# A change to a kernel

A Trainium2 kernel in Tile. Each change is traced through the code before it is run; then its result is given, and at the end why.

## The inputs

From the reference program:

~~~python
D_MODEL = 2048
BATCH = 1
SEQ = 256
DEPTH = 1
HEAD_DIM = 128
ATTN_GROUPS = ((128, 1), (512, 4), (2048, 16))
HEADS_PER_GROUP = 4
N_ATTN_HEADS = HEADS_PER_GROUP * len(ATTN_GROUPS)
ATTN_WIDTH = N_ATTN_HEADS * HEAD_DIM
ATTN_OUT_WIDTH = HEADS_PER_GROUP * HEAD_DIM
ROPE_THETA = 10000.0
POOL_WINDOWS = (2, 4, 8, 16)
POOL_GROUP_DIM = D_MODEL // 8
POOL_WIDTH = len(POOL_WINDOWS) * POOL_GROUP_DIM
N_MEM = 256
MEM_HEADS = 4
MEM_HEAD_DIM = D_MODEL // 8
MEM_WIDTH = MEM_HEADS * MEM_HEAD_DIM
N_BRANCHES = 3
IN_COLS = POOL_WIDTH + 3 * ATTN_WIDTH + MEM_WIDTH + N_BRANCHES * D_MODEL
D_FF = 5632
EPS = 1e-6
NEG = -1e30
kernel_name = "hybrid_gated_pool_dilated_mem_encoder"
_drawn_inputs = setup_inputs
def setup_inputs(seed: int = 0) -> dict:
    key = jax.random.key(seed)
    ks = iter(jax.random.split(key, 32))
    L = DEPTH
    def w(shape, fan_in):
        return jax.random.normal(next(ks), shape, jnp.float32) * fan_in ** -0.5
    def gain(shape):
        return 1.0 + 0.02 * jax.random.normal(next(ks), shape, jnp.float32)
    return {
        "x": jax.random.normal(next(ks), (BATCH, SEQ, D_MODEL), jnp.float32),
        "mem": jax.random.normal(next(ks), (BATCH, N_MEM, D_MODEL), jnp.float32),
        "positions": jnp.broadcast_to(jnp.arange(SEQ, dtype=jnp.int32), (BATCH, SEQ)),
        "ffn1_norm": gain((L, D_MODEL)),
        "ffn1_w_gate": w((L, D_MODEL, D_FF), D_MODEL),
        "ffn1_w_up": w((L, D_MODEL, D_FF), D_MODEL),
        "ffn1_w_down": w((L, D_FF, D_MODEL), D_FF),
        "mix_norm": gain((L, D_MODEL)),
        "w_in": w((L, D_MODEL, IN_COLS), D_MODEL),
        "b_gate": 0.01 * jax.random.normal(next(ks), (L, N_BRANCHES * D_MODEL), jnp.float32),
        "pool_w": w((L, len(POOL_WINDOWS), POOL_GROUP_DIM, POOL_GROUP_DIM), POOL_GROUP_DIM),
        "pool_scale": gain((L, POOL_WIDTH)),
        "mem_norm": gain((L, D_MODEL)),
        "w_mem_kv": w((L, D_MODEL, 2 * MEM_WIDTH), D_MODEL),
        "w_up_pool": w((L, POOL_WIDTH, D_MODEL), POOL_WIDTH),
        "w_up_attn": w((L, ATTN_OUT_WIDTH, D_MODEL), ATTN_OUT_WIDTH),
        "w_up_mem": w((L, MEM_WIDTH, D_MODEL), MEM_WIDTH),
        "w_out": w((L, D_MODEL, D_MODEL), D_MODEL),
        "ffn2_norm": gain((L, D_MODEL)),
        "ffn2_w_gate": w((L, D_MODEL, D_FF), D_MODEL),
        "ffn2_w_up": w((L, D_MODEL, D_FF), D_MODEL),
        "ffn2_w_down": w((L, D_FF, D_MODEL), D_FF),
        "final_norm": gain((D_MODEL,)),
    }
def setup_inputs(seed=0):
    import zlib
    import numpy as np
    out = dict(_drawn_inputs(seed))
    spreads = {}
    factors = {'ffn1_norm': 6.409,
     'mix_norm': 5.801,
     'b_gate': 35.837,
     'pool_scale': 20.088,
     'mem_norm': 35.058,
     'ffn2_norm': 25.261,
     'final_norm': 21.102}
    for name, (base, spread) in spreads.items():
        noise = np.random.default_rng([zlib.crc32(name.encode()), seed]).standard_normal(out[name].shape)
        drawn = base * np.exp(spread * noise) if base else spread * noise
        out[name] = __import__('jax').numpy.asarray(drawn.astype(out[name].dtype))
    for name, factor in factors.items():
        out[name] = (out[name] * factor).astype(out[name].dtype)
    return out
~~~

## The kernel

This version passes the check below. Parts that the changes do not touch are left out, as marked.

~~~python
from contextlib import ExitStack
import numpy as np
import concourse.bass as bass
import concourse.tile as tile
from concourse import mybir
from concourse._compat import with_exitstack
F32 = mybir.dt.float32
F32R = mybir.dt.float32r
BF16 = mybir.dt.bfloat16
I32 = mybir.dt.int32
AF = mybir.ActivationFunctionType
ALU = mybir.AluOpType
AX = mybir.AxisListType
P = 128
S = 256
T = S // P
D = 2048
KB = D // P
DFF = 5632
CW = 512
NCH = D // CW
EPS = 1e-6
NEG = -1e30
HEADS = 4
GROUPS = ((128, 1), (512, 4), (2048, 16))
WINDOWS = (2, 4, 8, 16)
POOLW = 1024
ATTNW = 1536
MEMW = 1024
C_Q = POOLW
C_K = C_Q + ATTNW
C_V = C_K + ATTNW
C_M = C_V + ATTNW
C_G = C_M + MEMW
# ... lines 35 to 42 stand in the diff
        314159265358979323846264338327950288419716939937510582097494459230781640628620899,
        10 ** 80,
    )
    rest = 1 / (2 * pi)
    parts = []
    for bits in (14, 26, 38, 50, 62):
        n = int(rest * 2 ** bits)
        parts.append(float(n) / 2.0 ** bits)
        rest -= Fraction(n, 2 ** bits)
    return parts
@with_exitstack
def tile_encoder_layer(ctx: ExitStack, tc: tile.TileContext, a: dict, out: bass.AP):
    nc = tc.nc
    sb = ctx.enter_context(tc.tile_pool(name="sb", bufs=1))
    ps = ctx.enter_context(tc.tile_pool(name="ps", bufs=1, space=bass.MemoryType.PSUM))
    count = [0]
    def nm(s):
# ... lines 60 to 66 stand in the diff
        return sb.tile(shape, dtype, tag="tmp", bufs=4, name=nm(name))
    def half_tmp(shape, dtype, name):
# ... lines 69 to 78 stand in the diff
            nc.vector.tensor_sub(lo, src, hi.bitcast(F32))
# ... lines 80 to 102 stand in the diff
        later.extend((f, soon) for f in work)
    def pop(ticks):
        due = max([k + 1 for k, (_, soon) in enumerate(later) if soon], default=0)
        n = max(-(-due // ticks), -(-len(later) // SPREAD))
        for _ in range(min(n, len(later))):
            later.pop(0)[0]()
# ... lines 109 to 120 stand in the diff
            order += [[(kb + k, t) for t in range(T)] for k in range(4)]
        if last:
            tail = sum(order[-6:], [])
            order = order[:-6] + [[x for x in tail if x[1] == t] for t in range(T)]
        W = {}
# ... lines 126 to 165 stand in the diff
        def piece(i):
            for j in range(4):
                nc.vector.transpose(to[32 * j : 32 * j + 32, :, :, i], frm[32 * i : 32 * i + 32, :, :, j])
        return [lambda i=i: piece(i) for i in range(4)]
    def transposed(src, gain=None):
        L = lslot()
        pending.add(id(L))
        y = tmp([P, 4, S], "turned")
        def split_piece(half):
            r = slice(2 * half, 2 * half + 2)
            if gain is None:
                split(L[:, 0, r], L[:, 1, r], y[:, r])
            else:
                for j in range(2 * half, 2 * half + 2):
                    split(L[:, 0, j], L[:, 1, j], y[:, j], gain[:, j : j + 1])
            if half:
                pending.discard(id(L))
        queue(*turn_pieces(y, src))
# ... lines 184 to 190 stand in the diff
    def rstd_of(ssq, nt=T, r=None):
        if r is None:
            r = rstd_tile(nt)
        v, q = small([P, nt]), small([P, nt])
        nc.vector.reduce_sum(v, ssq, axis=AX.X)
        nc.vector.tensor_scalar(v, v, 1.0 / D, EPS, op0=ALU.mult, op1=ALU.add)
        nc.scalar.activation(q, v, AF.Sqrt)
        nc.vector.reciprocal(r, q)
        nc.vector.tensor_mul(q, r, r)
        nc.vector.tensor_mul(q, q, v)
        nc.vector.tensor_scalar(q, q, -0.5, 1.5, op0=ALU.mult, op1=ALU.add)
        nc.vector.tensor_mul(r, r, q)
        return r
    def late_rstd(ssq):
        r = rstd_tile()
        queue(lambda: rstd_of(ssq, r=r))
# ... lines 207 to 271 stand in the diff
        freq = tmp([P, H], "freq")
        pos_i = sb.tile([P, T], I32, name="pos_i")
        pos = small([P, T], "pos")
        work = slot([P, 14, T * H], F32, "angle")
        hi_r = slot([P, T * H], F32R, "hi_r")
        whole = slot([P, 10, T * H], F32, "whole")
# ... lines 278 to 284 stand in the diff
            nc.vector.tensor_copy(pos, pos_i)
            for t in range(T):
                nc.vector.tensor_scalar(ang[:, t * H : (t + 1) * H], freq, pos[:, t : t + 1], None, op0=ALU.mult)
            nc.vector.tensor_copy(hi_r, ang)
            nc.vector.tensor_copy(hi, hi_r.bitcast(F32))
            nc.vector.tensor_sub(lo, ang, hi)
            for i, part in enumerate(turn_parts()):
                nc.vector.tensor_scalar(work[:, i], lo, part, None, op0=ALU.mult)
                nc.vector.tensor_scalar(work[:, 5 + i], hi, part, None, op0=ALU.mult)
        def within(m):
            nc.vector.tensor_scalar(whole, prod, m, -m, op0=ALU.add, op1=ALU.add)
            nc.vector.tensor_sub(prod, prod, whole)
        def wrap(x):
            nc.vector.tensor_scalar(whole[:, 0], x, ROUND, -ROUND, op0=ALU.add, op1=ALU.add)
            nc.vector.tensor_sub(x, x, whole[:, 0])
        def total():
            nc.vector.tensor_add(acc, work[:, 4], work[:, 9])
            wrap(acc)
            for i in (3, 8, 2, 7, 1, 6, 0, 5):
                nc.vector.tensor_add(acc, acc, work[:, i])
                wrap(acc)
        def tables():
            quarter = ang
            nc.vector.tensor_scalar_add(quarter, acc, 0.25)
            wrap(quarter)
            scale = float(np.float32(2 * np.pi))
            for t in range(T):
                c, s = quarter[:, t * H : (t + 1) * H], acc[:, t * H : (t + 1) * H]
                nc.scalar.activation(rope[:, t, 0, :H], c, AF.Sin, scale=scale)
                nc.scalar.activation(rope[:, t, 0, H:], c, AF.Sin, scale=scale)
                nc.scalar.activation(rope[:, t, 1, :H], s, AF.Sin, scale=-scale)
                nc.scalar.activation(rope[:, t, 1, H:], s, AF.Sin, scale=scale)
        return [load, angles, lambda: within(ROUND_FAR), lambda: within(ROUND), total, tables]
    mem_lhs_in = []
    mem_rstd = []
    def mem_pieces():
        ssq = ssq_tile()
        def squares(t):
            mt = slot([P, D], F32, "mem")
            nc.sync.dma_start(out=mt, in_=a["mem"][t * P : (t + 1) * P, :])
            for n in range(NCH):
                sumsq(ssq, t, n, mt[:, n * CW : (n + 1) * CW])
            if t == T - 1:
                mem_rstd.append(rstd_of(ssq))
        def operand(n):
            L = lslot()
            for f in chunk_lhs(L, a["memT"], n, g_mem):
# ... lines 332 to 347 stand in the diff
        src = X[:, :, n * CW : (n + 1) * CW]
# ... lines 349 to 355 stand in the diff
    )
    rstd2 = late_rstd(ssq2)
    def scaled_copy(dst, acc, r):
        def copy(t):
            nc.scalar.activation(dst[:, t], acc[t], AF.Copy, scale=r[:, t : t + 1])
        queue(*(lambda t=t: copy(t) for t in range(T)), soon=True)
    def scaled_split(dst, acc, r):
        def part(t):
            split(dst[:, 0, t], dst[:, 1, t], acc[t], r[:, t : t + 1])
        queue(*(lambda t=t: part(t) for t in range(T)), soon=True)
    w_in = a["w_in"]
    mem_lhs = [lslot() for _ in range(2)]
    THREE = ((1, 0), (0, 0), (0, 1))
    def mem_head(qT, kT, v, h):
        state = {}
        def scores():
            b = bank([P, T, S])
# ... lines 373 to 381 left out
            scale = 256 ** -0.5
            nc.vector.reduce_max(mx, b, axis=AX.X)
            nc.vector.tensor_scalar(mx, mx, -scale, None, op0=ALU.mult)
            p = half_tmp([P, T, S], F32, "pm")
            for t in range(T):
                nc.scalar.activation(
                    p[:, t], b[:, t], AF.Exp, bias=mx[:, t : t + 1], scale=scale, accum_out=den[:, t : t + 1]
                )
            nc.vector.reciprocal(den, den)
            for t in range(T):
                nc.vector.tensor_scalar(p[:, t], p[:, t], den[:, t : t + 1], None, op0=ALU.mult)
            state["p"] = p
        def turn(i):
            if i == 0:
                state["y"] = half_tmp([P, 2, S], F32, "pmT")
                state["turn"] = turn_pieces(state["y"], state["p"])
            state["turn"][i]()
        def values(L):
            y = state["y"]
            pT = tmp([P, 2, 2, S], "pTs", F32R)
            split(pT[:, 0], pT[:, 1], y)
            b = bank([P, 2, S])
# ... lines 404 to 412 left out
            split(L[:, 0, j : j + 2], L[:, 1, j : j + 2], b)
        return scores, turn, values
    for n in range(2):
        acc = gemm(mem_lhs_in, a["w_mem_kv"], 0, n * CW)
        s = tmp([P, T, CW], "km")
        scaled_copy(s, acc, mem_rstd[0])
        kT = transposed(s)
        acc = gemm(mem_lhs_in, a["w_mem_kv"], 0, MEMW + n * CW)
        v = slot([P, 2, T, CW], F32R, "vm")
        scaled_split(v, acc, mem_rstd[0])
        acc = gemm(lhs_mix, w_in, 0, C_M + n * CW)
        s = tmp([P, T, CW], "qm")
        scaled_copy(s, acc, rstd2)
        qT = transposed(s)
        pending.add(id(mem_lhs[n]))
        heads = [mem_head(qT, kT, v, h) for h in range(2)]
        turns = [[lambda i=i, turn=turn: turn(i) for i in range(4)] for _, turn, _ in heads]
        values = [lambda values=values, n=n: values(mem_lhs[n]) for _, _, values in heads]
        queue(heads[0][0])
        queue(*turns[0])
        queue(heads[1][0], values[0])
        queue(*turns[1])
        queue(values[1])
        queue(lambda n=n: pending.discard(id(mem_lhs[n])))
    band = slot([P, 4, T, S], F32R, "band")
    band_f = slot([P, 4, T, S], F32, "band_f")
    nc.sync.dma_start(out=band_f, in_=a["band"])
    def convert_band(g):
        nc.scalar.activation(band[:, g : g + 2], band_f[:, g : g + 2], AF.Copy)
    queue(*(lambda g=g: convert_band(g) for g in (0, 2)))
    pool_lhs = [lslot(), lslot()]
    def pooling(n, u):
        inv = tmp([P, 2, S], "inv")
        nc.sync.dma_start(out=inv, in_=a["inv_count"][:, 2 * n : 2 * n + 2, :])
        pw_f = tmp([P, 4, S], "pool_w")
# ... lines 448 to 450 left out
        pw = lslot()
        split(pw[:, 0], pw[:, 1], pw_f)
        pooled = lslot()
        for g in range(2):
            b = bank([P, 2, S])
            for cb in range(2):
                c = (2 * g + cb) * P
                for kb in range(T):
                    for part in (1, 0):
                        nc.tensor.matmul(
                            b[:, cb], u[:, part, kb, c : c + P], band[:, 2 * n + g, kb],
                            start=kb == 0 and part == 1, stop=kb == T - 1 and part == 0,
                        )
            m = tmp([P, 2, S], "mean")
            nc.vector.tensor_mul(m, b, inv[:, g].unsqueeze(1).to_broadcast([P, 2, S]))
            r = slice(2 * g, 2 * g + 2)
            split(pooled[:, 0, r], pooled[:, 1, r], m)
        L = pool_lhs[n]
        for g in range(2):
            b = bank([P, 2, S])
            for db in range(2):
                for cb in range(2):
                    j = 2 * g + cb
                    c = slice(db * P, (db + 1) * P)
# ... lines 475 to 479 left out
            for db in range(2):
                j = 2 * g + db
                s = pool_scale[:, 4 * n + j : 4 * n + j + 1]
                split(L[:, 0, j], L[:, 1, j], b[:, db], s)
    for n in range(2):
        pending.add(id(pool_lhs[n]))
        acc = gemm(lhs_mix, w_in, 0, n * CW)
        u = slot([P, 2, T, CW], F32R, "u")
        scaled_split(u, acc, rstd2)
        queue(lambda n=n, u=u: pooling(n, u))
        queue(lambda n=n: pending.discard(id(pool_lhs[n])))
    merged = [slot([P, T, 2 * CW], F32, "merged") for _ in range(2)]
# ... lines 492 to 498 stand in the diff
        acc = gemm(lhs_mix, w_in, 0, C_G + i * D + n * CW)
        g = tmp([P, T, CW], "gate")
        def gate(t, acc=acc):
            nc.vector.scalar_tensor_tensor(
                g[:, t], acc[t], rstd2[:, t : t + 1], bg, op0=ALU.mult, op1=ALU.add
            )
            nc.scalar.activation(g[:, t], g[:, t], AF.Sigmoid)
        queue(*(lambda t=t: gate(t) for t in range(T)), soon=True)
        if beside is not None:
            queue(beside)
        y = gemm(lhs, w_up, 0, n * CW)
        m = merged_chunk(n)
        def merge(t):
            if first:
                nc.vector.tensor_mul(m[:, t], y[t], g[:, t])
            else:
                nc.vector.tensor_mul(g[:, t], y[t], g[:, t])
                nc.vector.tensor_add(m[:, t], m[:, t], g[:, t])
        queue(*(lambda t=t: merge(t) for t in range(T)), soon=True)
    for n in range(NCH):
        gated(0, n, pool_lhs, a["w_up_pool"], True)
    def scale_rope():
        for t in range(T):
            nc.vector.tensor_scalar(rope[:, t], rope[:, t], rstd2[:, t : t + 1], None, op0=ALU.mult)
# ... lines 523 to 529 stand in the diff
            r = tmp([P, T, CW], "rot")
            s = tmp([P, T, CW], "swap")
            def rotate(t, acc=acc, r=r, s=s):
                src = acc[t].rearrange("p (h d) -> p h d", h=HEADS)
                rt = r[:, t].rearrange("p (h d) -> p h d", h=HEADS)
                st = s[:, t].rearrange("p (h d) -> p h d", h=HEADS)
                cos, sin = rope[:, t, 0], rope[:, t, 1]
                nc.vector.tensor_mul(rt, src, cos.unsqueeze(1).to_broadcast([P, HEADS, P]))
                nc.vector.tensor_mul(
                    st[:, :, :H], src[:, :, H:], sin[:, :H].unsqueeze(1).to_broadcast([P, HEADS, H])
                )
                nc.vector.tensor_mul(
                    st[:, :, H:], src[:, :, :H], sin[:, H:].unsqueeze(1).to_broadcast([P, HEADS, H])
                )
                nc.vector.tensor_add(r[:, t], r[:, t], s[:, t])
            queue(*(lambda t=t, f=rotate: f(t) for t in range(T)), soon=True)
            queue(*turn_pieces(qkT[g][:, sel], r))
        acc = gemm(lhs_mix, w_in, 0, C_V + g * CW)
        scaled_copy(values[g], acc, rstd2)
    attn_lhs = [lslot()]
    def scores(h, state):
        p = tmp([P, T, 2 * S], "p")
        for t in range(T):
            b = bank([P, 2 * S])
            blk = slice(t * P, (t + 1) * P)
            nc.tensor.matmul(b[:, :S], qkT[0][:, 0, h, blk], qkT[0][:, 1, h], start=True, stop=True)
            for g in (1, 2):
                c = S + (g - 1) * P
# ... lines 558 to 560 left out
            nc.vector.tensor_add(p[:, t], b, mask[:, t])
        mx, den = small([P, T]), small([P, T])
        scale = 128 ** -0.5
        nc.vector.reduce_max(mx, p, axis=AX.X)
        nc.vector.tensor_scalar(mx, mx, -scale, None, op0=ALU.mult)
        for t in range(T):
            nc.scalar.activation(
                p[:, t], p[:, t], AF.Exp, bias=mx[:, t : t + 1], scale=scale, accum_out=den[:, t : t + 1]
            )
        nc.vector.reciprocal(den, den)
        for t in range(T):
            nc.vector.tensor_scalar(p[:, t], p[:, t], den[:, t : t + 1], None, op0=ALU.mult)
        state["pT"] = tmp([P, 4, S], "pT")
        state["turn"] = turn_pieces(state["pT"], p)
    def mix_values(h, pT):
        b = bank([P, S])
        cols = slice(h * P, (h + 1) * P)
        for mb in range(T):
            nc.tensor.matmul(b, values[0][:, mb, cols], pT[:, mb], start=mb == 0, stop=False)
        for g in (1, 2):
            for t in range(T):
                blk = slice(t * P, (t + 1) * P)
                nc.tensor.matmul(
                    b[:, blk], values[g][:, t, cols], pT[:, 1 + g, blk], start=False, stop=g == 2 and t == T - 1
                )
        split(attn_lhs[0][:, 0, h], attn_lhs[0][:, 1, h], b)
    for n in range(NCH):
        state = {}
        queue(lambda h=n, state=state: scores(h, state))
        queue(*(lambda i=i, state=state: state["turn"][i]() for i in range(4)))
        gated(2, n, mem_lhs, a["w_up_mem"], False, lambda h=n, state=state: mix_values(h, state["pT"]))
    pending.add(id(attn_lhs[0]))
    queue(lambda: pending.discard(id(attn_lhs[0])))
    merged_lhs = []
# ... lines 595 to 601 stand in the diff
        xs = X[:, :, n * CW : (n + 1) * CW]
        def residual(t, n=n, acc=acc, xs=xs):
# ... lines 604 to 618 stand in the diff
            nc.scalar.activation(one, ssq4[:, 0, :1], AF.Sqrt)
        if n == NCH - 1:
            r = rstd_of(ssq4[:, t : t + 1], 1)
            rows = slice(t * P, (t + 1) * P)
            for c0, c1, c2 in ((0, 640, 1024), (1024, 1664, 2048)):
                nc.vector.tensor_scalar(XG[t][:, c0:c1], XG[t][:, c0:c1], r, None, op0=ALU.mult)
                nc.scalar.activation(XG[t][:, c1:c2], XG[t][:, c1:c2], AF.Copy, scale=r)
                (nc.scalar if c0 else nc.sync).dma_start(out=out[rows, c0:c2], in_=XG[t][:, c0:c2])
    ffn(lhs3, [rstd3], a["ffn2_w_gate"], a["ffn2_w_up"], a["ffn2_w_down"], after2)
    flush()
_MATRICES = [
    "ffn1_w_gate", "ffn1_w_up", "ffn1_w_down", "w_in", "w_mem_kv",
    "w_up_pool", "w_up_attn", "w_up_mem", "w_out", "ffn2_w_gate", "ffn2_w_up", "ffn2_w_down",
]
def _token_order():
    r = np.arange(16).reshape(4, 4).T.reshape(-1)
    return (r[:, None] + 16 * np.arange(S // 16)).reshape(-1)
def _constants():
    i = _token_order()
    blocks = i.reshape(T, P)
    near = np.abs(blocks[:, :, None] - i) <= GROUPS[0][0] // 2
    apart = blocks[:, :, None] - blocks[:, None, :]
    keep = np.concatenate([near] + [apart % dil == 0 for _, dil in GROUPS[1:]], axis=2)
    mask = np.where(keep, 0.0, NEG).astype(np.float32).transpose(1, 0, 2)
    bands, counts = [], []
    for w in WINDOWS:
        lo, hi = np.clip(i - w // 2, 0, S), np.clip(i + w // 2 + 1, 0, S)
        inside = (i[:, None] >= lo) & (i[:, None] < hi)
        bands.append(inside - (hi - lo) * np.eye(S))
        counts.append(hi - lo)
    band = np.stack(bands).astype(np.float32).reshape(4, T, P, S).transpose(2, 0, 1, 3)
    inv = np.float32(1) / np.stack(counts).astype(np.float32)
    freq = np.float32(10000.0) ** (-np.arange(64, dtype=np.float32) / np.float32(64))
    return {
        "mask": mask,
        "band": band,
        "inv_count": np.broadcast_to(inv, (P, 4, S)),
        "freq": np.broadcast_to(freq.astype(np.float32), (P, 64)),
    }
def kernel(**inputs):
    import concourse.bacc as _bacc
    from concourse.bass_utils import run_bass_kernel_spmd as _run
    i = {k: np.asarray(v) for k, v in inputs.items()}
    order = _token_order()
    x = i["x"][0][order]
    def columns(v):
        return v.reshape(-1, P).T
    def blocks(v):
        return v.reshape(S, KB, P).transpose(2, 1, 0)
    def tiles(w):
        k, n = w.shape
        w = w.reshape(k // CW, 4, P, n // CW, CW).transpose(3, 0, 2, 1, 4)
        return w.reshape(n // CW, k // CW, P, 4 * CW)
    arrays = {
        "x": x,
        "xT": blocks(x),
        "mem": i["mem"][0],
        "memT": blocks(i["mem"][0]),
        "positions": i["positions"][0][order].reshape(T, P).T,
# ... lines 678 to 680 left out
        "final_norm": i["final_norm"].reshape(1, D),
    }
    for k in _MATRICES:
        arrays[k] = tiles(i[k][0])
# ... lines 685 to 687 left out
    arrays = {f"in_{k}": np.ascontiguousarray(v) for k, v in arrays.items()}
    nc = _bacc.Bacc("TRN2", target_bir_lowering=False, num_devices=1)
    args = {
        k[3:]: nc.dram_tensor(k, v.shape, mybir.dt.from_np(v.dtype), kind="ExternalInput").ap()
        for k, v in arrays.items()
    }
    out = nc.dram_tensor("out", (S, D), F32, kind="ExternalOutput").ap()
# ... lines 695 to 700 left out
~~~

## The check

Each version is built for the chip and then run in the instruction-level simulator with its race detector on. The run must end, and the outputs must be finite and agree with the reference within bounds. A version can fail by a data race, a semaphore race, a deadlock, NaN or inf, wrong values, a read of memory that it has not written, or a refusal by the build. The simulator fills memory that was never written with NaN and refuses most reads of bytes that still belong to an earlier tile. Tile gives a tile its slot at its first write; tiles of one tag take their slots in the order in which the code first writes them, while other ready work may be reordered; a deadlock over slots is found when the kernel is built.

## Change 1, to the kernel above

~~~diff
--- before.py
+++ after.py
@@ -35,8 +35,11 @@
 ROUND = 1.5 * 2.0 ** 23
 ROUND_FAR = 1.5 * 2.0 ** 33
 WARM = 9
-SPREAD = 16
-QUARTERS = {1: (0,), 2: (1,), 3: (2, 3)}
+SPREAD = 32
+SEVEN = (0, 2, 5)
+OPENING = (1, 0, 3, 2, 4, 5, 6, 7)
+QUARTERS = {3: (0,), 2: (1,), 4: (2,), 5: (3,)}
+PARTS = ((0, 2), (2, 5), (5, 8), (8, 11))
 def turn_parts():
     from fractions import Fraction
     pi = Fraction(
@@ -60,7 +63,7 @@
         count[0] += 1
         return f"{s}{count[0]}"
     def slot(shape, dtype=F32, name="slot"):
-        return sb.tile(shape, dtype, tag="slot", bufs=13, name=nm(name))
+        return sb.tile(shape, dtype, tag="slot", bufs=14, name=nm(name))
     def lslot():
         return slot([P, 2, 4, S], F32R, "lhs")
     def tmp(shape, name="tmp", dtype=F32):
@@ -69,10 +72,15 @@
         return sb.tile(shape, dtype, tag="half", bufs=2, name=nm(name))
     def small(shape, name="sm"):
         return sb.tile(shape, F32, tag="small", bufs=10, name=nm(name))
-    def acc_tile():
-        return ps.tile([P, T, CW], F32, tag="acc", bufs=2, name=nm("acc"))
-    def bank(shape):
-        return ps.tile(shape, F32, tag="bank", bufs=4, name=nm("bank"))
+    def psum(i, shape, name="bank"):
+        return ps.tile(shape, F32, tag=f"p{i}", bufs=1, name=nm(name))
+    turn = {"acc": 0, "bank": 0}
+    def acc_banks(sets=((0, 1), (2, 3))):
+        turn["acc"] += 1
+        return [psum(i, [P, CW], "acc") for i in sets[turn["acc"] % len(sets)]]
+    def bank(shape, among=(4, 5, 6, 7)):
+        turn["bank"] += 1
+        return psum(among[turn["bank"] % len(among)], shape)
     def split(hi, lo, src, scale=None):
         if scale is None:
             nc.scalar.activation(hi, src, AF.Copy)
@@ -80,23 +88,44 @@
         else:
             nc.scalar.activation(hi, src, AF.Copy, scale=scale)
             nc.vector.scalar_tensor_tensor(lo, src, scale, hi.bitcast(F32), op0=ALU.mult, op1=ALU.subtract)
-    def weights(w, row, col, piece=4, beside=()):
+    def operands():
+        return [sb.tile([P, 4, CW], F32R, tag=tag, bufs=2, name=nm(tag)) for tag in ("wh", "wl")]
+    def weights(w, row, col):
         wf = sb.tile([P, 4, CW], F32, tag="wf", bufs=3, name=nm("wf"))
-        block = w[col // CW, row // CW].rearrange("p (k c) -> p k c", k=4)
+        nc.sync.dma_start(out=wf, in_=w[col // CW, row // CW].rearrange("p (k c) -> p k c", k=4))
+        wh, wl = operands()
+        for r in (slice(0, 2), slice(2, 4)):
+            split(wh[:, r], wl[:, r], wf[:, r])
+        return wh, wl
+    def pair_weights(w, cols, j, seven, piece=2, beside=()):
+        wf = sb.tile([P, 4, CW], F32, tag="wf", bufs=3, name=nm("wf"))
         beside = list(beside)
-        halves = [
-            [sb.tile([P, 2, CW], F32R, tag=tag, bufs=4, name=nm(tag)) for tag in ("wh", "wl")] for _ in range(2)
-        ]
-        for k in range(0, 4, piece):
-            if beside:
-                beside.pop(0)()
-            nc.sync.dma_start(out=wf[:, k : k + piece], in_=block[:, k : k + piece])
-            step = min(piece, 2)
-            for j in range(k, k + piece, step):
-                wh, wl = halves[j // 2]
-                r = slice(j % 2, j % 2 + step)
-                split(wh[:, r], wl[:, r], wf[:, j : j + step])
-        return halves
+        wh, wl = operands()
+        raw = 3 if seven else 4
+        for n in range(2):
+            block = w[n][cols[n] // CW, j // 2].rearrange("p (k c) -> p k c", k=4)
+            for k in range(0, 2, piece):
+                if beside:
+                    beside.pop(0)()
+                r = slice(2 * n + k, 2 * n + k + piece)
+                nc.sync.dma_start(out=wf[:, r], in_=block[:, 2 * (j % 2) + k : 2 * (j % 2) + k + piece])
+                if piece < 2:
+                    split(wh[:, r], wl[:, r], wf[:, r])
+        if not seven:
+            if piece == 2:
+                for r in (slice(0, 2), slice(2, 4)):
+                    split(wh[:, r], wl[:, r], wf[:, r])
+            return wh, wl
+        sums = slot([P, 4, CW], F32, "sums")
+        nc.vector.tensor_add(sums[:, 0:2], wf[:, 1:3], wf[:, 3:4].to_broadcast([P, 2, CW]))
+        nc.vector.tensor_add(sums[:, 2], sums[:, 0], wf[:, 2])
+        nc.vector.tensor_add(sums[:, 3], sums[:, 2], wf[:, 0])
+        th, tl = slot([P, 4, CW], F32R, "sumsh"), slot([P, 4, CW], F32R, "sumsl")
+        for r in (slice(0, 2), slice(2, 4)):
+            nc.scalar.activation(th[:, r], sums[:, r], AF.Copy)
+        nc.vector.tensor_sub(tl, sums, th.bitcast(F32))
+        split(wh[:, :3], wl[:, :3], wf[:, :3])
+        return wh, wl, th, tl
     later = []
     pending = set()
     def queue(*work, soon=False):
@@ -109,12 +138,8 @@
     def flush():
         while later:
             later.pop(0)[0]()
-    def gemm(lhs, w, row, col, before=None, piece=None, last=False):
-        if last:
-            parts = [bank([P, CW]) for _ in range(T)]
-        else:
-            acc = acc_tile()
-            parts = [acc[:, t] for t in range(T)]
+    def gemm(lhs, w, row, col, last=False, sets=((0, 1), (2, 3))):
+        parts = acc_banks(sets)
         n = 4 * len(lhs)
         order = []
         for kb in range(0, n, 4):
@@ -126,40 +151,176 @@
         for pairs in order:
             for kb, t in pairs:
                 if kb // 4 not in W:
-                    beside = before(kb // 4) if before is not None else ()
-                    W[kb // 4] = weights(w, row + kb * P, col, piece(kb // 4) if piece else 4, beside or ())
+                    W[kb // 4] = weights(w, row + kb * P, col)
                 L = lhs[kb // 4]
                 if t == 0 and kb % 4 == 0 and id(L) in pending:
                     flush()
-                if t == 0 and kb % 2 == 0 and kb:
-                    pop((n - kb) // 2)
-                wh, wl = W[kb // 4][kb // 2 % 2]
-                hi = L[:, 0, kb % 4, t * P : (t + 1) * P]
-                lo = L[:, 1, kb % 4, t * P : (t + 1) * P]
-                nc.tensor.matmul(parts[t], lo, wh[:, kb % 2], start=kb == 0, stop=False)
-                nc.tensor.matmul(parts[t], hi, wh[:, kb % 2], start=False, stop=False)
-                nc.tensor.matmul(parts[t], hi, wl[:, kb % 2], start=False, stop=kb == n - 1)
+                if t == 0 and kb:
+                    pop(n - kb)
+                wh, wl = W[kb // 4]
+                k = kb % 4
+                hi = L[:, 0, k, t * P : (t + 1) * P]
+                lo = L[:, 1, k, t * P : (t + 1) * P]
+                nc.tensor.matmul(parts[t], lo, wh[:, k], start=kb == 0, stop=False)
+                nc.tensor.matmul(parts[t], hi, wh[:, k], start=False, stop=False)
+                nc.tensor.matmul(parts[t], hi, wl[:, k], start=False, stop=kb == n - 1)
         return parts
+    SEVEN_PRODUCTS = {
+        "q1": (2, 0, 1), "q6": (6, 1, 2), "q7": (5, 1, 1), "q5": (4, 1, 0), "q2": (0, 0, 0), "q4": (1, 1, 3), "q3": (7, 0, 2),
+    }
+    EIGHT_PRODUCTS = {"q2": (0, 0), "q4": (1, 0), "q3": (0, 1), "q8": (1, 1)}
+    BANK = {"q1": 0, "q6": 1, "q7": 2, "q5": 3, "q2": 4, "q4": 5, "q3": 6, "q8": 7}
+    def pair_gemm(lhs, w, cols, order, out, after_seven=(), before=None, pieces=None):
+        Q = {}
+        def product(q, lhsh, lhsl, wh, wl, first, final):
+            if q not in Q:
+                Q[q] = psum(BANK[q], [P, CW], q)
+            nc.tensor.matmul(Q[q], lhsl, wh, start=first, stop=False)
+            nc.tensor.matmul(Q[q], lhsh, wh, start=False, stop=False)
+            nc.tensor.matmul(Q[q], lhsh, wl, start=False, stop=final)
+        def steps(j, W, uses, total):
+            kind, L = lhs[j]
+            if kind:
+                for q, (i, sums, b) in SEVEN_PRODUCTS.items():
+                    uses[q] += 1
+                    yield q, (L[:, 0, i], L[:, 1, i], W[2 * sums][:, b], W[2 * sums + 1][:, b]), uses[q] == 1, uses[q] == total[q]
+            else:
+                tile, half = L
+                for q, (t, n) in EIGHT_PRODUCTS.items():
+                    for k in range(2):
+                        uses[q] += 1
+                        tok = slice(t * P, (t + 1) * P)
+                        b = 2 * n + k
+                        yield q, (
+                            tile[:, 0, 2 * half + k, tok], tile[:, 1, 2 * half + k, tok], W[0][:, b], W[1][:, b]
+                        ), uses[q] == 1, uses[q] == total[q]
+        sevens = [j for j in order if lhs[j][0]]
+        total = {q: 0 for q in BANK}
+        for j in order:
+            if lhs[j][0]:
+                for q in SEVEN_PRODUCTS:
+                    total[q] += 1
+            else:
+                for q in EIGHT_PRODUCTS:
+                    total[q] += 2
+        uses = {q: 0 for q in BANK}
+        left = sum(7 if lhs[j][0] else 8 for j in order)
+        for j in order:
+            if id(lhs[j]) in pending:
+                flush()
+            beside = before(j) if before is not None else ()
+            W = pair_weights(w, cols, j, lhs[j][0], pieces(j) if pieces else 2, beside or ())
+            for i, (q, ops, first, final) in enumerate(steps(j, W, uses, total)):
+                product(q, *ops, first, final)
+                left -= 1
+                if final:
+                    finish(q, Q, out)
+                if left:
+                    pop(left)
+            if j == sevens[-1]:
+                queue(*after_seven, soon=True)
+    def finish(q, Q, out):
+        (c11, c21), (c12, c22) = [[out[n][:, t] for t in range(T)] for n in range(2)]
+        if q == "q1":
+            nc.scalar.activation(c11, Q["q1"], AF.Copy)
+        elif q == "q6":
+            Q["v"] = half_tmp([P, CW], F32, "v")
+            nc.vector.tensor_sub(Q["v"], Q["q6"], c11)
+        elif q == "q7":
+            nc.vector.tensor_sub(c21, Q["q7"], Q["v"])
+        elif q == "q5":
+            nc.vector.tensor_add(c12, Q["q5"], Q["v"])
+            nc.vector.tensor_sub(c22, Q["q5"], c21)
+        else:
+            c = {"q2": c11, "q4": c21, "q3": c12, "q8": c22}[q]
+            nc.vector.tensor_add(c, Q[q], c)
     one = sb.tile([P, 1], F32, name="one")
     nc.vector.memset(one, 1.0)
     nc.scalar.activation(one, one, AF.Copy)
     idle_in = slot([P, CW], BF16, "idle")
     nc.vector.memset(idle_in, 0.0)
-    idle_out = bank([P, CW])
+    idle_out = psum(7, [P, CW], "idle")
     for _ in range(WARM):
         nc.tensor.matmul(idle_out, idle_in[:, :P], idle_in, start=True, stop=True)
     gains = sb.tile([P, 4 * KB + 8], F32, name="gains")
     nc.sync.dma_start(out=gains, in_=a["gains"])
     g_ffn1, g_mix, g_mem, g_ffn2 = (gains[:, i * KB : (i + 1) * KB] for i in range(4))
     pool_scale = gains[:, 4 * KB :]
+    ident = sb.tile([P, P], F32, name="ident")
+    nc.gpsimd.memset(ident, 1.0)
+    nc.gpsimd.affine_select(
+        out=ident, in_=ident, pattern=[[-1, P]], base=0, channel_multiplier=1, compare_op=ALU.is_equal, fill=0.0
+    )
     X = sb.tile([P, T, D], F32, name="X")
-    def chunk_lhs(L, src, n, gain, piece=4):
+    def chunk_lhs(L, src, n, gain):
         xt = tmp([P, 4, S], "xt")
-        def part(j):
-            nc.sync.dma_start(out=xt[:, j : j + piece], in_=src[:, 4 * n + j : 4 * n + j + piece, :])
-            for k in range(j, j + piece):
+        def part():
+            nc.sync.dma_start(out=xt, in_=src[:, 4 * n : 4 * n + 4, :])
+            for k in range(4):
                 split(L[:, 0, k], L[:, 1, k], xt[:, k], gain[:, 4 * n + k : 4 * n + k + 1])
-        return [lambda j=j: part(j) for j in range(0, 4, piece)]
+        return [part]
+    def pair_tiles():
+        kept, tiles = [], []
+        for j in range(KB // 2):
+            if j in SEVEN:
+                tiles.append((True, slot([P, 2, 8, P], F32R, "seven")))
+            else:
+                if len(kept) % 2 == 0:
+                    shared = lslot()
+                kept.append(j)
+                tiles.append((False, (shared, (len(kept) - 1) % 2)))
+        return tiles
+    def fill_pair(place, src, gain):
+        seven, L = place
+        if not seven:
+            tile, half = L
+            def part(k):
+                j = 2 * half + k
+                split(tile[:, 0, j], tile[:, 1, j], src()[:, k], gain[:, k : k + 1])
+            return [lambda k=k: part(k) for k in range(2)]
+        F = tmp([P, 8, P], "blocks")
+        def own(k):
+            nc.scalar.activation(
+                F[:, 2 * k : 2 * k + 2], src()[:, k].rearrange("p (t c) -> p t c", t=T), AF.Copy, scale=gain[:, k : k + 1]
+            )
+        def sums():
+            nc.vector.tensor_sub(F[:, 4], F[:, 3], F[:, 1])
+            nc.vector.tensor_sub(F[:, 5], F[:, 2], F[:, 3])
+            nc.vector.tensor_sub(F[:, 6], F[:, 2], F[:, 4])
+            nc.vector.tensor_sub(F[:, 7], F[:, 0], F[:, 6])
+        def parts():
+            split(L[:, 0], L[:, 1], F)
+        return [lambda: own(0), lambda: own(1), sums, parts]
+    def turn_steps(src, half, among, then):
+        state = {}
+        def one(k, t):
+            if not state:
+                state["b"] = bank([P, 2, S], among)
+            c = (2 * half + k) * P
+            nc.tensor.transpose(state["b"][:, k, t * P : (t + 1) * P], src[:, t, c : c + P], ident)
+        return [lambda k=k, t=t: one(k, t) for k in range(2) for t in range(T)] + then(lambda: state["b"])
+    def turned_lhs(src, among, gain=None):
+        L = lslot()
+        pending.add(id(L))
+        def then(half):
+            def part(b, k=slice(0, 2)):
+                r = slice(2 * half + k.start, 2 * half + k.stop)
+                split(L[:, 0, r], L[:, 1, r], b()[:, k], None if gain is None else gain[:, r])
+                if half and k.stop == 2:
+                    pending.discard(id(L))
+            if gain is None:
+                return lambda b: [lambda: part(b)]
+            return lambda b: [lambda k=k: part(b, slice(k, k + 1)) for k in range(2)]
+        return L, [f for half in range(2) for f in turn_steps(src, half, among, then(half))]
+    def turned_pairs(places, n, src, among, gain):
+        pieces = []
+        for half in range(2):
+            place = places[2 * n + half]
+            pending.add(id(place))
+            g = gain[:, 2 * half : 2 * half + 2]
+            pieces += turn_steps(src, half, among, lambda b, place=place, g=g: fill_pair(place, b, g))
+            pieces.append(lambda place=place: pending.discard(id(place)))
+        return pieces
     def turn_pieces(dst, src):
         to = dst.rearrange("p k (t i c) -> p t k i c", t=T, c=32)
         frm = src.rearrange("p t (k j c) -> p t k j c", j=4, c=32)
@@ -184,7 +345,7 @@
         queue(*(lambda half=half: split_piece(half) for half in range(2)))
         return L
     def sumsq(ssq, t, n, src):
-        junk = sb.tile([P, CW], BF16, tag="junk", bufs=1, name=nm("junk"))
+        junk = half_tmp([P, CW], BF16, "junk")
         nc.scalar.activation(junk, src, AF.Square, accum_out=ssq[:, t, n : n + 1])
     def rstd_tile(nt=T):
         return sb.tile([P, nt], F32, tag="rstd", bufs=4, name=nm("rstd"))
@@ -207,65 +368,64 @@
         return r
     def ssq_tile():
         return sb.tile([P, T, NCH], F32, tag="ssq", bufs=2, name=nm("ssq"))
-    lhs1 = [lslot() for _ in range(NCH)]
+    lhs1 = pair_tiles()
     ssq1 = ssq_tile()
     rstd1 = []
-    def load_x(n):
-        return chunk_lhs(lhs1[n], a["xT"], n, g_ffn1, 1 if n == 0 else 2)
-    def load_rows(k, then):
-        quarters = QUARTERS.get(k, ())
-        for q in quarters:
+    def load_x(j):
+        xt = half_tmp([P, 2, S], F32, "xt")
+        step = 1 if j == OPENING[0] else 2
+        fill = fill_pair(lhs1[j], lambda: xt, g_ffn1[:, 2 * j : 2 * j + 2])
+        def part(k):
+            nc.sync.dma_start(out=xt[:, k : k + step], in_=a["xT"][:, 2 * j + k : 2 * j + k + step, :])
+            for f in fill[k : k + step] if step == 1 else fill:
+                f()
+        def rows(q):
             t, half = q // 2, slice((q % 2) * D // 2, (q % 2 + 1) * D // 2)
             nc.sync.dma_start(out=X[:, t, half], in_=a["x"][t * P : (t + 1) * P, half])
-            def squares(q=q, t=t):
+            def squares():
                 for n in (2 * (q % 2), 2 * (q % 2) + 1):
                     sumsq(ssq1, t, n, X[:, t, n * CW : (n + 1) * CW])
             queue(squares)
-        if QUARTERS[3][-1] in quarters:
-            queue(lambda: rstd1.append(rstd_of(ssq1)))
-            queue(*then, soon=True)
+        pieces = [lambda k=k: part(k) for k in range(0, 2, step)]
+        return pieces + [lambda q=q: rows(q) for q in QUARTERS.get(j, ())]
     def ffn(lhs, rstd, w_gate, w_up, w_down, after_chunk, operand=None, first=None, side=()):
-        side = list(side)
-        done = 0
-        for part, chunks in enumerate(((0, 6), (6, 11))):
+        for part, chunks in enumerate(PARTS):
             hT = []
+            turns = []
             for c in range(*chunks):
                 opening = c == 0 and first is not None
-                kw = dict(before=first, piece=lambda k: 1 if k == 0 else 2) if opening else {}
-                gate = gemm(lhs, w_gate, 0, c * CW, **kw)
-                s = tmp([P, T, CW], "silu")
-                def silu(t, s=s, gate=gate):
-                    nc.scalar.activation(s[:, t], gate[t], AF.Silu, scale=rstd[0][:, t : t + 1])
-                after = [lambda t=t, f=silu: f(t) for t in range(T)]
-                if not opening:
-                    queue(*after, soon=True)
-                if side:
-                    queue(side.pop(0))
-                up = gemm(lhs, w_up, 0, c * CW, before=(lambda k: load_rows(k, after)) if opening else None)
-                def product(t, s=s, up=up):
+                kw = dict(before=first, pieces=lambda j: 1 if j == OPENING[0] else 2) if opening else {}
+                g, u = tmp([P, T, CW], "gate"), tmp([P, T, CW], "up")
+                order = OPENING if opening else range(KB // 2)
+                pair_gemm(lhs, (w_gate, w_up), (c * CW, c * CW), order, (g, u), turns, **kw)
+                if opening:
+                    queue(lambda: rstd.append(rstd_of(ssq1)), soon=True)
+                def silu(t, g=g):
+                    nc.scalar.activation(g[:, t], g[:, t], AF.Silu, scale=rstd[0][:, t : t + 1])
+                def product(t, g=g, u=u):
                     nc.vector.scalar_tensor_tensor(
-                        s[:, t], up[t], rstd[0][:, t : t + 1], s[:, t], op0=ALU.mult, op1=ALU.mult
+                        u[:, t], u[:, t], rstd[0][:, t : t + 1], g[:, t], op0=ALU.mult, op1=ALU.mult
                     )
-                queue(*(lambda t=t, f=product: f(t) for t in range(T)), soon=True)
-                hT.append(transposed(s))
-                if side:
-                    queue(side.pop(0))
+                queue(*(lambda t=t, f=f: f(t) for t in range(T) for f in (silu, product)), soon=True)
+                L, turns = turned_lhs(u, (0, 1) if c + 1 < chunks[1] else (4, 5))
+                hT.append(L)
+            queue(*turns)
+            pieces = list(side[part]) if side else []
             for n in range(NCH):
-                last = part == 1 and n == NCH - 1 and first is None
-                acc = gemm(hT, w_down, done * CW, n * CW, last=last)
-                def residual(t, n=n, acc=acc, part=part):
+                final = part == len(PARTS) - 1
+                acc = gemm(
+                    hT, w_down, chunks[0] * CW, n * CW, last=final and n == NCH - 1 and first is None, sets=((0, 1), (2, 3))
+                )
+                def residual(t, n=n, acc=acc, final=final):
                     xs = X[:, t, n * CW : (n + 1) * CW]
                     nc.vector.scalar_tensor_tensor(xs, acc[t], 0.5, xs, op0=ALU.mult, op1=ALU.add)
-                    if part == 1:
+                    if final:
                         after_chunk(n, t)
                 queue(*(lambda t=t, f=residual: f(t) for t in range(T)), soon=True)
-                if part == 1 and operand is not None:
+                if final and operand is not None:
                     operand(n)
-                if side:
-                    queue(side.pop(0))
-            done = chunks[1]
-        assert not side
-    mask = sb.tile([P, T, 2 * S], F32, name="mask")
+                for _ in range(-(-len(pieces) // (NCH - n))):
+                    queue(pieces.pop(0))
     rope = sb.tile([P, T, 2, P], F32, name="rope")
     H = 64
     def rope_pieces():
@@ -278,7 +438,6 @@
         ang, hi, lo, acc = work[:, 10], work[:, 11], work[:, 12], work[:, 13]
         prod = work[:, :10]
         def load():
-            nc.sync.dma_start(out=mask, in_=a["mask"])
             nc.sync.dma_start(out=freq, in_=a["freq"])
             nc.sync.dma_start(out=pos_i, in_=a["positions"])
         def angles():
@@ -332,16 +491,9 @@
                 f()
             mem_lhs_in.append(L)
         return [lambda t=t: squares(t) for t in range(T)], [lambda n=n: operand(n) for n in range(NCH)]
-    def idle():
-        pass
     def side_work():
         mem_ssq, mem_ops = mem_pieces()
-        pieces = rope_pieces()
-        pieces = [idle] + pieces + [idle] + mem_ssq
-        pieces += [idle] * (12 + NCH - len(pieces)) + [idle, idle]
-        for f in mem_ops:
-            pieces += [f, idle]
-        return pieces
+        return [rope_pieces(), mem_ssq, [], mem_ops]
     lhs_mix = []
     ssq2 = ssq_tile()
     def after1(n, t):
@@ -349,7 +501,9 @@
         sumsq(ssq2, t, n, src[:, t])
     def operand1(n):
         src = X[:, :, n * CW : (n + 1) * CW]
-        lhs_mix.append(transposed(src, g_mix[:, 4 * n : 4 * n + 4]))
+        L, pieces = turned_lhs(src, (4, 5, 6, 7), g_mix[:, 4 * n : 4 * n + 4])
+        lhs_mix.append(L)
+        queue(*pieces)
     ffn(
         lhs1, rstd1, a["ffn1_w_gate"], a["ffn1_w_up"], a["ffn1_w_down"], after1,
         operand1, first=load_x, side=side_work(),
@@ -492,7 +646,7 @@
     def merged_chunk(n):
         return merged[n // 2][:, :, (n % 2) * CW : (n % 2 + 1) * CW]
     def gated(i, n, lhs, w_up, first, beside=None):
-        bg = sb.tile([P, CW], F32, tag="bg", bufs=2, name=nm("bg"))
+        bg = half_tmp([P, CW], F32, "bg")
         nc.sync.dma_start(
             out=bg, in_=a["b_gate"][:, i * D + n * CW : i * D + (n + 1) * CW].partition_broadcast(P)
         )
@@ -523,7 +677,10 @@
     queue(scale_rope)
     qkT = [slot([P, 2, HEADS, S], F32, "qkT") for _ in GROUPS]
     v01 = slot([P, 2, T, CW], F32, "v01")
-    values = [v01[:, 0], v01[:, 1], slot([P, T, CW], F32, "v2")]
+    v2 = slot([P, 2, T, CW], F32, "v2")
+    values = [v01[:, 0], v01[:, 1], v2[:, 0]]
+    mask = v2[:, 1]
+    nc.sync.dma_start(out=mask, in_=a["mask"])
     for g in range(3):
         for sel, c0 in enumerate((C_Q, C_K)):
             acc = gemm(lhs_mix, w_in, 0, c0 + g * CW)
@@ -595,7 +752,7 @@
     for n in range(NCH):
         gated(1, n, attn_lhs, a["w_up_attn"], False)
         merged_lhs.append(transposed(merged_chunk(n)))
-    lhs3 = []
+    lhs3 = pair_tiles()
     ssq3 = ssq_tile()
     for n in range(NCH):
         acc = gemm(merged_lhs, a["w_out"], 0, n * CW)
@@ -604,15 +761,18 @@
             nc.vector.tensor_add(xs[:, t], acc[t], xs[:, t])
             sumsq(ssq3, t, n, xs[:, t])
         queue(*(lambda t=t, f=residual: f(t) for t in range(T)), soon=True)
-        lhs3.append(transposed(xs, g_ffn2[:, 4 * n : 4 * n + 4]))
+        queue(*turned_pairs(lhs3, n, xs, (4, 5, 6, 7), g_ffn2[:, 4 * n : 4 * n + 4]))
     rstd3 = late_rstd(ssq3)
     ssq4 = ssq_tile()
-    gf = slot([P, D], F32, "gf")
-    XG = [slot([P, D], F32, "xg") for _ in range(T)]
+    gains4 = []
+    XG = []
     def after2(n, t):
         c = slice(n * CW, (n + 1) * CW)
         if n == 0 and t == 0:
-            nc.sync.dma_start(out=gf, in_=a["final_norm"].partition_broadcast(P))
+            gains4.append(slot([P, D], F32, "gf"))
+            XG.extend(slot([P, D], F32, "xg") for _ in range(T))
+            nc.sync.dma_start(out=gains4[0], in_=a["final_norm"].partition_broadcast(P))
+        gf = gains4[0]
         sumsq(ssq4, t, n, X[:, t, c])
         nc.vector.tensor_mul(XG[t][:, c], X[:, t, c], gf[:, c])
         if n == 2 and t == T - 1:
~~~

### Trace

1. Hunks in order.
- Constants: SPREAD goes from 16 to 32; SEVEN, OPENING, QUARTERS and PARTS are set.
- Tag "slot" goes from 13 to 14 bufs. PSUM becomes eight one-buffer tags p0..p7; acc uses p0-p3, bank() uses p4-p7.
- weights returns [P,4,CW] wh/wl with 2 bufs each. pair_weights is new, with sums slots.
- gemm pops per kb. pair_gemm and finish form seven products for a pair.
- ident is added, with PE transposes in turn_steps; fill_pair fills operands.
- junk and bg move to tag "half".
- load_x is by pair. ffn runs four parts. The side list is per part and queued only during the down gemms.
- mask moves into v2[:, 1].
- lhs3 becomes pairs; gf and XG are allocated late.

2. Are the seven products algebraically right? wf holds B11, B21, B12, B22 in order, and F holds A11, A21, A12, A22. So F4=A22-A21, F5=A12-A22, F6=A12-A22+A21, F7=A11-F6. The sums are B21+B22, B12+B22, B21+B22+B12 and the total of all four.
- c11 = q1+q2 = A12·B21+A11·B11.
- c21 = q7-q6+q1+q4 = A22·B21+A21·B11.
- c12 = q5+q6-q1+q3 = A11·B12+A12·B22.
- c22 = q5-(q7-q6+q1)+q8, which gives A21·B12+A22·B22.

The last uses c21 before q4 is added. q1, q6, q7 and q5 end at j=5, and q4 ends at j=7, so the order holds. The eight-product path adds into the same four corners.

3. Do product banks meet the transposes? Each q has its own tag. The turns come after the last seven (j=5) and use p0/p1, whose q1 and q6 have then been read by finish. With 16 products left, the `soon` work is emptied by pop(1). The last chunk's turns use p4/p5 after q2 and q4 finish. A later q1 on p0 may stand in code before the residual that reads the acc there, but that residual needs nothing of q1, so reordering lets it through. Start flags are per q, one group to a bank; the transposes accumulate nothing, so the zero region of the Trainium skill's PSUM page does no harm here.

4. Does finish obey operand rules? `tensor_sub(Q["v"], Q["q6"], c11)` and the others read one PSUM tensor each, within that page's limit. ident is made on GpSimd in SBUF. tl is an F32R output as in split. These are legal.

5. Opening: is all of x loaded? j=1 has piece=1, so four beside calls for two parts. Each other j has two calls, for one part and at most one rows entry. QUARTERS covers quarters 0 to 3 at j=3, 2, 4, 5. The rstd append is queued after the squares and before silu. All written before use.

6. Space. Growth is 8192 (slot) + 512 (ident); savings are mask 4096, bg 4096, junk 1024. In bytes: slot 114688, tmp 16384, half 4096, wf 24576, wh/wl 32768, X 16384, rope 2048, ident 512, gains 288, and about 600 of small tiles, near 212350 against about 212,800. It is 512 below the earlier version, so it fits.

7. Slots in ffn1: lhs1 takes 6 (three sevens, three shared), hT up to 3, one sums set 3: 12 of 14. Of the rope's 3, at most two at a time are live, with 6+2 hT, or with 6+3 sums before the first hT of part 1. In attention: lhs_mix 4, mem_lhs 2, merged 2, qkT 3, v01, v2, attn_lhs: 14 exactly. With 13 earlier, the attn_lhs write could stand back with its results in the four banks until qkT freed. No cycle appears.

8. Tag "half", 2 bufs: v lives from q6 to q5 while junk takes the other. Is bg caught between pm and pmT? The pool scaled_split is `soon`, so the second pool gemm empties the memory heads before the first bg. No cycle.

9. Is the side work done before its results are read? `mem_ops` is now side[3], queued one per n by `for _ in range(-(-len(pieces) // (NCH - n))): queue(pieces.pop(0))`, after each down gemm of part 3. Each, when run, does `mem_lhs_in.append(L)`. The reader is `acc = gemm(mem_lhs_in, a["w_mem_kv"], 0, n * CW)`, with `n = 4 * len(lhs)` fixed at entry.

10. By hand, part 3 (8,11), so hT has 3 entries and each down gemm has 12 kb and 11 pops. At n=0, the pending hT[2] flushes, leaving the queue empty. After it are queued residual 2, operand1's turns 2·(4+2)=12, op0: 15 entries.
- n=1: due 2, ceil(15/32)=1, one per tick; 11 run, 4 left, with op0 last of them. Add 15: 19.
- n=2: 11 run, op0 among them; 8 left, op1 at their end. Add 15: 23.
- n=3: due 10, one per tick; 11 run, op1 eighth; 12 left with op2 last. Add 15: 27, op3 last.

11. Does anything flush before the memory loop? After ffn come `rstd2 = late_rstd(ssq2)`, which only queues, the definitions, `mem_lhs = [lslot() ...]`, and then the gemm. gemm takes the length before any pop. Even if the pops were more eager, op3 is queued after the last down gemm and cannot have run. In the previous code the operands were side pieces before part 1's down gemms, whose flushes and pops preceded this read.

12. Consequence: at entry mem_lhs_in holds 2 operands, so n=8 and the loop contracts rows 0..1023 of w_mem_kv out of 2048. start is at kb 0, stop at kb 7: the group is well formed, finite and ordered. kT for the first two memory heads misses half its contraction. No index error arises, since kb//4 stays within 0 and 1, and no unwritten bytes are read. The next gemm takes whatever length has been reached.

13. Remaining places. mask is loaded into v2[:, 1] before scores adds it, and values[2] is v2[:, 0], disjoint. lhs3's tuples persist in the list, so id(place) matches `id(lhs[j]) in pending`. gf and XG are filled before use.

14. Weighing: no build refusal, race or slot cycle was found. The short contraction is certain on every schedule because it is fixed at trace time. It corrupts memory keys, hence softmax weights and a gated branch, by far more than rounding. The forecast is a completed run with finite but wrong outputs.

Verdict before the run: it gives wrong values (chance of passing: 4 in 100).

### Result

The version deadlocked.

~~~text
DeadlockException: Deadlock detected!
Tile bank1495_11470 (needed by I-11471, InstMatmult from kernel.py::300) is waiting for a slot of tag 'p5' of pool 'ps' (bufs=1); all of that tag's slots are held by q41488_11425.
Tile bank1503_11517 (needed by I-11518, InstMatmult from kernel.py::300) is waiting for a slot of tag 'p6' of pool 'ps' (bufs=1); all of that tag's slots are held by q31489_11430.
Tile wh1529_11728 (needed by I-11741, InstActivation from kernel.py::86) is waiting for a slot of tag 'wh' of pool 'sb' (bufs=2); all of that tag's slots are held by wh1520_11655, wh1523_11688.
Tile wf1545_11809 (needed by I-11812, InstDMACopy from kernel.py::111) is waiting for a slot of tag 'wf' of pool 'sb' (bufs=3); all of that tag's slots are held by wf1512_11611, wf1528_11727, wf1541_11775.
If the tiles on a line above must be live at the same time, raise bufs= for their tag or give some of them another tag.
  line 855, in kernel: with tile.TileContext(nc) as tc:
~~~

## Trying a fix

bank1495 waits for p5, held by q41488; bank1503 waits for p6, held by q31489. The wh and wf lines are weights backed up behind them. Both banks are `turned_pairs` work left in the queue when ffn2 begins. Its first `pair_gemm` opens q4 and q3 at pair 0; `pop` then issues the transposes for pairs 6 and 7. q4 and q3 close only at pair 7, whose operands, like pair 6's, come from those transposes: a cycle. Setting lhs3's turns on p4-p7, which products also hold, caused it. The turns must precede the first product, so a `flush()` goes before that `ffn`; flushing at pair 6 is too late. Steps 10 to 12's short `mem_lhs_in` is the same deferred work, and gets a `flush()` before its reader.

~~~diff
--- before.py
+++ after.py
@@ -509,4 +509,5 @@
         operand1, first=load_x, side=side_work(),
     )
+    flush()
     rstd2 = late_rstd(ssq2)
     def scaled_copy(dst, acc, r):
@@ -785,4 +786,5 @@
                 nc.scalar.activation(XG[t][:, c1:c2], XG[t][:, c1:c2], AF.Copy, scale=r)
                 (nc.scalar if c0 else nc.sync).dma_start(out=out[rows, c0:c2], in_=XG[t][:, c0:c2])
+    flush()
     ffn(lhs3, [rstd3], a["ffn2_w_gate"], a["ffn2_w_up"], a["ffn2_w_down"], after2)
     flush()
~~~

With the queue empty before ffn2, every bank on p4-p7 is written and read ahead of q2, q4, q3 and q8, and all lhs3 pairs are filled. The other flush gives the memory gemm four operands: lhs_mix 4 plus mem_lhs_in 4 plus hT 3 is 11 of 14 slots. No tile is added. The remaining risk is a fault later in ffn2 that the deadlock hid, such as its late gf and XG slots; the code shows none. Chance of passing: 85 in 100.

The patched version passed the check.

The run confirms that with both flushes no deadlock remains and the values agree with the reference; it was not run on a chip. The flush before ffn2 cures the cycle and puts the queued turns of pairs 5, 6 and 7 in code ahead of the first products instead of between them. The try's "must precede the first product" is stricter than needed: a turn has to be coded before the product that holds its bank's tag opens, not before q1. The short `mem_lhs_in` is also not the same work as lhs3's turns; it is another case of work left in the queue. A flush at the start of `pair_gemm`, taken if any of its operands is still pending, should serve as well; it was not run. Neither flush was tested alone, so the run by itself does not prove either of them needed.

## Why change 1 failed

A tile takes its slot at its first write, and tiles of one tag are first written in code order. With bufs=1, a tile of the same tag coded after an open product waits for that product's last reader. The rule comes from the check's description and the message.

The starting kernel was protected: `transposed` used no PSUM, and `acc` and `bank` were separate tags.

On a chip. The build stops while the instructions are being ordered, so no program exists and nothing reaches a chip.

The trace in hindsight. The forecast was wrong. Step 3 asks whether product banks meet the transposes but follows only `turned_lhs(u, (0, 1) ...)` and `(4, 5)`. It never takes `queue(*turned_pairs(lhs3, n, xs, (4, 5, 6, 7), ...))` into the next `pair_gemm`. Step 13 reaches `lhs3` but checks only identity.

Counting as step 10 did shows the gap. The four `w_out` gemms leave 0, 3, 6 and 9 old pieces at their ends. With the last chunk's two residuals and fourteen pieces, and the late rstd, 26 are queued when q1 opens. `if id(lhs[j]) in pending` cannot help, since the pieces are issued long before j=6. Step 14 therefore missed a slot cycle that is there, and its forecast of a completed run is false.

Steps 9 to 12 recount correctly: two entries of `mem_lhs_in` at the memory gemm, so a half contraction. That second fault is real in the code, but no run showed it, because the build stopped first. In the patched version the `flush()` before `rstd2` appends the other two operands before the reader.

To carry over. When an open accumulation holds every slot of a tag, as with the single-buffer PSUM tags here, count which deferred pieces are coded inside it. Check whether any of them needs a slot of that tag for something the accumulation waits for before it can close.
